# A change to a kernel

A Trainium2 kernel in raw Bass. Each change is traced through the code before it is run; then its result is given, and at the end why.

## The inputs

From the reference program:

~~~python
D_MODEL = 1024
BATCH = 1
SEQ = 2048
DEPTH = 1
DEC_BATCH = 8
DEC_SEQ = 4
PAST_LEN = 8192
PAGE_SIZE = 128
HEAD_DIM = 64
MIX_WIDTH = D_MODEL
ATTN_SCALE = HEAD_DIM ** -0.5
H_A = MIX_WIDTH // 4 // HEAD_DIM
HKV_A = H_A // 2
WIN_A = 128
H_C = MIX_WIDTH // 4 // HEAD_DIM
HKV_C = H_C
C_BRANCHES = ((128, 1), (512, 4), (2048, 16))
WIN_C_MAX = 2048
D_INNER_B = MIX_WIDTH // 2
SSM_HEAD_DIM = 64
H_B = D_INNER_B // SSM_HEAD_DIM
SSM_GROUPS = 2
D_STATE = 128
CONV_K = 4
CONV_DIM = D_INNER_B + 2 * SSM_GROUPS * D_STATE
SSD_CHUNK = 128
D_FF = 4 * D_MODEL
NUM_BUCKETS = 32
REL_MAX_DIST = 2048
BLOCK = 128
EPS = 1e-6
IN_SPLITS = (H_A * HEAD_DIM, HKV_A * HEAD_DIM, HKV_A * HEAD_DIM,
             H_C * HEAD_DIM, HKV_C * HEAD_DIM, HKV_C * HEAD_DIM,
             D_INNER_B, CONV_DIM, H_B)
IN_COLS = sum(IN_SPLITS)
kernel_name = "hymba_swa_ssd_dilated_decoder_step"
~~~

The reference program's inputs, by name, type and shape:

~~~text
x_prompt: float32 [1, 2048, 1024]
x_sample: float32 [8, 4, 1024]
cache_a_k: float32 [1, 8, 128, 2, 64]
cache_a_v: float32 [1, 8, 128, 2, 64]
cache_c_k: float32 [1, 8, 2048, 4, 64]
cache_c_v: float32 [1, 8, 2048, 4, 64]
state_ssm: float32 [1, 8, 8, 64, 128]
state_conv: float32 [1, 8, 3, 1024]
norm_mix_g: float32 [1, 1024]
w_in: float32 [1, 1024, 2824]
a_q_norm_g: float32 [1, 64]
a_k_norm_g: float32 [1, 64]
a_sinks: float32 [1, 4]
c_q_norm_g: float32 [1, 64]
c_k_norm_g: float32 [1, 64]
rel_bias: float32 [32, 8]
conv_w: float32 [1, 4, 1024]
conv_b: float32 [1, 1024]
dt_bias: float32 [1, 8]
a_log: float32 [1, 8]
d_skip: float32 [1, 8]
ssm_norm_g: float32 [1, 512]
w_out: float32 [1, 1024, 1024]
norm_mlp_g: float32 [1, 1024]
w_up: float32 [1, 1024, 4096]
w_down: float32 [1, 4096, 1024]
~~~

## The kernel

This version passes the check below. Parts that the changes do not touch are left out, as marked.

~~~python
from contextlib import ExitStack
import collections
import itertools
import math
import numpy as np
import concourse.bass as bass
from concourse import mybir
from concourse.alu_op_type import AluOpType as ALU
ACT = mybir.ActivationFunctionType
AX = mybir.AxisListType
F32 = mybir.dt.float32
F16 = mybir.dt.float16
BF16 = mybir.dt.bfloat16
P = 128
D = 1024
KT = D // P
SEQ, DEC_N, DEC_T = 2048, 8, 4
NS = DEC_N * DEC_T
TOK = SEQ + NS
NT = SEQ // P
HD = 64
# ... lines 22 to 28 left out
WS = 64.0
# ... lines 30 to 36 left out
class Alloc:
    def __init__(self, nc, ctx, stage, before=None):
        self.nc, self.ctx, self.stage, self.before = nc, ctx, stage, before
# ... lines 40 to 42 left out
    def sb(self, name, shape, dt=F32):
        return self.ctx.enter_context(self.nc.sbuf_tensor(f"{self.stage}_{name}", shape, dt))
    def ps(self, name, shape, dt=F32):
        return self.ctx.enter_context(self.nc.psum_tensor(f"{self.stage}_{name}", shape, dt))
    def sem(self, name):
        self.own.append(self.nc.alloc_semaphore(f"{self.stage}_{name}"))
        return self.own[-1]
    def sems(self, name, n):
        return [self.sem(f"{name}{i}") for i in range(n)]
# ... lines 52 to 64 left out
def spread(ap, shape):
    return ap.unsqueeze(len(ap.shape)).to_broadcast(shape)
def tokens(nc, io, before):
    with ExitStack() as ctx:
        a = Alloc(nc, ctx, "tok", before)
        BLOCKS = ((1024, 4, P), (SEQ, 1, NS), (1536, 4, P), (0, 4, P), (512, 4, P))
        NBK, SMP = len(BLOCKS), 1
        NTURN, NPROD, RW, RT = 2, 6, 4, 4
        u = a.sb("u", [P, 2, 2, KT, BW], F16)
        w_raw = a.sb("w_raw", [P, RW, TC])
        w_hi = a.sb("w_hi", [P, KT, TC], F16)
        w_lo = a.sb("w_lo", [P, KT, TC], F16)
        z_raw = a.sb("z_raw", [P, 2, 8, P])
# ... lines 78 to 83 stand in the diff
        ss = a.sb("ss", [P, 2, 4])
        rr = a.sb("rr", [P, 2, 4])
# ... lines 86 to 89 left out
        ident = a.sb("ident", [P, P])
        g_mix = a.sb("g_mix", [P, KT])
# ... lines 92 to 101 left out
        turned = [a.ps(f"turned{i}", [P, 512]) for i in range(NTURN)]
        prod = [a.ps(f"prod{i}", [P, 512]) for i in range(NPROD)]
        first_in, const_in, made, hot_in, lines_out, conv_in, conv_set, conv_kept, conv_out, g_ready = (
            a.sem(s) for s in ("first_in", "const_in", "made", "hot_in", "lines_out", "conv_in", "conv_set", "conv_kept", "conv_out", "g_ready"))
        w_in, x_in, z_in, z_out, u_out, tok_out = (
# ... lines 107 to 114 stand in the diff
            a.sem(s) for s in ("col_done", "col_taken", "tap", "conv_done", "silu_done", "col_out"))
        N_CONST = 6
        w_src = io["w_in"].rearrange("(k p) c -> p k c", p=P)
        def plan():
# ... lines 119 to 124 stand in the diff
                    yield "w", 0, k // 2, 0
# ... lines 126 to 142 stand in the diff
                        yield "prod", n, j, q
                        if todo and (j or q):
                            yield todo.pop(0)
                        if n == 2 and j < 3:
                            for i in range(8 + 3 * j + q, 9 + 3 * j + q):
                                if i < 16:
                                    yield "line", 0, i, 0
# ... lines 150 to 152 left out
        units = list(plan())
        tile_no, order, need, last_use = {}, {}, {}, {}
        counts = collections.Counter()
# ... lines 156 to 165 left out
        for kind, n, j, q in units:
# ... lines 167 to 173 left out
            elif kind == "prod":
                if q == 0:
                    tile_no[n, j] = len(tile_no)
                take_bank(("prod", n, j, q), taken)
            elif kind == "z":
                take_bank(("col", j), col_taken)
        def free(eng, *key):
# ... lines 181 to 188 stand in the diff
            return (512 * q, min(512, TC - 512 * q))
        with nc.Block() as block:
            @block.sync
            def _(sp):
                def load_x(n):
                    row, tiles, nt = BLOCKS[n]
# ... lines 195 to 200 stand in the diff
                        sp.wait_ge(wl_ready, k - RW + 1)
                    sp.dma_start(w_raw[:, k % RW, 0:QKV], w_src[:, k, 0:QKV]).then_inc(w_in[k % RW], 16)
                    sp.dma_start(w_raw[:, k % RW, QKV:TC], w_src[:, k, QKV + ZX:]).then_inc(w_in[k % RW], 16)
# ... lines 204 to 210 left out
                def store_u(n):
                    sp.wait_ge(ul_ready, turn_no[n, KT - 1] + 1)
# ... lines 213 to 218 stand in the diff
                    sp.wait_ge(tok_ready, t + 1)
                    sp.dma_start(io["tok"][row + j * P:row + j * P + nt, :], tok[0:nt, t % RT, :]).then_inc(tok_out[t % RT], 16)
# ... lines 221 to 225 left out
                sp.wait_ge(made, 1)
                sp.dma_start(table[0:32, :], io["rel_bias"]).then_inc(hot_in, 16)
                load_x(0)
# ... lines 229 to 234 stand in the diff
                for i, src in enumerate(("a_q_norm_g", "a_k_norm_g", "c_q_norm_g", "c_k_norm_g")):
# ... lines 236 to 242 left out
                store_line(0)
# ... lines 244 to 257 stand in the diff
                            store_u(n)
# ... lines 259 to 268 left out
                sp.dma_start(io["zs"].rearrange("(k p) t -> p k t", p=P)[:, :, SEQ:TOK], col_s[:, 0:4, :]).then_inc(col_out, 16)
                sp.dma_start(io["xc"].rearrange("(k p) t -> p k t", p=P)[:, :, SEQ:TOK], col_s[:, 4:12, :]).then_inc(col_out, 16)
                sp.wait_ge(conv_out, 16)
# ... lines 272 to 277 stand in the diff
                    sp.wait_ge(tok_out[i], 16 * len(range(i, 17, RT)))
            @block.gpsimd
            def _(pool):
                a.clear_last(pool)
                pool.memset(table[:, :], 1.0).then_inc(made, 1)
                pool.memset(eps[:, :], EPS).then_inc(made, 1)
# ... lines 284 to 289 left out
                for (n, j), t in tile_no.items():
                    nt = BLOCKS[n][2]
                    pool.wait_ge(head_scaled, t + 1)
                    pool.tensor_tensor(tok[0:nt, t % RT, 0:384], tok[0:nt, t % RT, 0:384], g_head[0:nt, 0:6, :].rearrange("p h d -> p (h d)"), ALU.mult)
                    pool.tensor_tensor(tok[0:nt, t % RT, 512:1024], tok[0:nt, t % RT, 512:1024],
                                       g_head[0:nt, 6:14, :].rearrange("p h d -> p (h d)"), ALU.mult).then_inc(tok_ready, 1)
# ... lines 296 to 298 left out
            def _(act):
                act.wait_ge(made, 2)
                act.preload_act_table_set("natural_log_exp_and_others")
                def rms(n):
# ... lines 303 to 309 stand in the diff
                    act.wait_ge(squared, tiles_before[n] + tiles)
                    act.activation(ss[0:nt, n % 2, 0:tiles], ss[0:nt, n % 2, 0:tiles], ACT.Ln, bias=eps[0:nt, :], scale=1.0 / D).then_inc(logged, 1)
                    act.wait_ge(logged, n + 1)
                    act.activation(rr[0:nt, n % 2, 0:tiles], ss[0:nt, n % 2, 0:tiles], ACT.Exp, scale=-0.5).then_inc(rms_ready, 1)
                def turn(n, k):
# ... lines 315 to 323 stand in the diff
                    bank, count = order["prod", n, j, q]
                    c0, w = cols(q)
# ... lines 326 to 328 left out
                    act.activation(tok[0:nt, t % RT, c0:c0 + w], bank[0:nt, 0:w], ACT.Copy, scale=1.0 / WS).then_inc(taken, 1)
                def heads(n, j):
                    t = tile_no[n, j]
                    nt = BLOCKS[n][2]
# ... lines 333 to 345 left out
                def col(c):
                    bank, _ = order["col", c]
# ... lines 348 to 350 left out
                    else:
                        act.activation(raw_s[:, c - 4, :, 3:7], bank[:, 0:NS].rearrange("p (n t) -> p n t", t=DEC_T), ACT.Copy,
                                       scale=1.0 / WS).then_inc(col_taken, 1)
                last_tile = last_z = None
                for kind, n, j, q in units:
                    if kind == "line" and j % 2:
                        act.wait_ge(line_done, j + 1)
                        if j >= 8:
# ... lines 359 to 367 stand in the diff
                        split_w(j)
# ... lines 369 to 385 left out
                    elif kind == "silu":
                        col(last_z)
                        heads(*last_tile)
                        act.wait_ge(conv_done, KT)
# ... lines 390 to 406 stand in the diff
                def head_sums(n, j):
                    t = tile_no[n, j]
                    nt = BLOCKS[n][2]
                    dve.wait_ge(taken, order["prod", n, j, 1][1])
                    if t:
                        dve.wait_ge(head_sum, t)
                    here = tok[0:nt, t % RT, :]
# ... lines 414 to 417 left out
                def head_scale(n, j):
                    t = tile_no[n, j]
                    nt = BLOCKS[n][2]
# ... lines 421 to 428 left out
                def conv(c):
# ... lines 430 to 435 left out
                    dst = col_s[:, c, :].rearrange("p (n t) -> p n t", t=DEC_T)
                    dve.tensor_scalar(dst, src[3], cw[:, k, 3:4], cb[:, k:k + 1], ALU.mult, ALU.add).then_inc(tap, 1)
                    for i in range(2):
                        dve.wait_ge(tap, 3 * k + i + 1)
                        dve.scalar_tensor_tensor(dst, src[i], cw[:, k, i:i + 1], dst, ALU.mult, ALU.add).then_inc(tap, 1)
                    dve.wait_ge(tap, 3 * k + 3)
                    dve.scalar_tensor_tensor(dst, src[2], cw[:, k, 2:3], dst, ALU.mult, ALU.add).then_inc(conv_done, 1)
                last_tile = last_z = None
                for kind, n, j, q in units:
                    if kind == "line" and j % 2 == 0:
                        dve.wait_ge(line_done, j + 1)
# ... lines 447 to 457 stand in the diff
                    elif kind == "pair":
# ... lines 459 to 462 left out
                    elif kind == "prod":
# ... lines 464 to 478 left out
            def _(pe):
# ... lines 480 to 492 stand in the diff
                    rows = slice(j * nt, (j + 1) * nt)
                    hi, lo = (u_of(n, part, k, BLOCKS[n][1] * nt)[:, rows] for part in range(2))
                    for i, (l, r) in enumerate(((hi, w_hi), (lo, w_hi), (hi, w_lo))):
                        last = pe.matmul(bank[0:nt, 0:w], l, r[:, k, c0:c0 + w], start=k == 0 and i == 0, stop=k == KT - 1 and i == 2, skip_group_check=True)
                    return last
                def pair():
                    for k in range(KT):
                        pe.wait_ge(ul_ready, turn_no[0, k] + 1)
# ... lines 501 to 524 left out
                for kind, n, j, q in units:
                    if kind == "line":
                        if j == 0:
                            pe.wait_ge(hot_in, 32)
                        free(pe, "line", j)
# ... lines 530 to 538 stand in the diff
                    elif kind == "prod":
                        one(n, j, q)
# ... lines 541 to 552 left out
def settle(nc, io, before):
    with ExitStack() as ctx:
        a = Alloc(nc, ctx, "settle", before)
        with nc.Block() as block:
            @block.gpsimd
            def _(pool):
# ... lines 559 to 561 left out
PIECES = (((0, 512),), ((512, 512),), ((1024, 512),), ((1536, 256), (1792, 288)))
NB = len(PIECES)
BW = 544
HF = 8
NDENSE, NSPARSE = 2, 6
def core(nc, io, before):
    with ExitStack() as ctx:
        a = Alloc(nc, ctx, "core", before)
        with ExitStack() as early:
            early.enter_context(nc.sbuf_tensor("core_pu", [P, 2, 2, KT, BW], F16))
            pu = before.left
            conv_raw = early.enter_context(nc.sbuf_tensor("core_conv_raw", [P, KT, 515], F32))
            col = early.enter_context(nc.sbuf_tensor("core_col", [P, 2, 4, 512], F32))
# ... lines 575 to 591 left out
        R, RW, AHEAD, XR = 5, 2, 2, 3
        ring = a.sb("ring", [P, R, 8, 2, P], F16)
        with ExitStack() as early:
            staged = early.enter_context(nc.sbuf_tensor("core_staged", [P, RW, 10 * P], F32))
        w_raw = [staged[:, i, 0:8 * P].rearrange("p (k c) -> p k c", c=P) for i in range(RW)]
        piece = a.sb("piece", [P, 10 * P])
# ... lines 598 to 606 stand in the diff
        sink = a.sb("sink", [P, 4])
        halo = a.sb("halo", [P, KT, 3])
        dense = [a.ps(f"dense{i}", [P, 512]) for i in range(NDENSE)]
        spare = [a.ps(f"spare{i}", [P, 512]) for i in range(NSPARSE)]
        kept_w = io["kept_w"]
# ... lines 612 to 619 stand in the diff
        y_done, y_act, y_dve, y_out, ys_out = a.sem("y_done"), a.sem("y_act"), a.sem("y_dve"), a.sems("y_out", 2), a.sem("ys_out")
        RQ, RK, RV, RO = 3, 3, 5, 4
# ... lines 622 to 632 left out
        turned, qk_hi, qk_ready, vh_ready, v_ready, s_done, top, maxed, neg_ready, p_ready, p_turned, hi_ready, lo_ready, o_done, o_ready = (
            a.sem(s) for s in ("turned", "qk_hi", "qk_ready", "vh_ready", "v_ready", "s_done", "top", "maxed", "neg_ready", "p_ready", "p_turned", "hi_ready",
                               "lo_ready", "o_done", "o_ready"))
# ... lines 636 to 657 left out
        rms = a.sb("rms", [P, 2, P])
# ... lines 659 to 667 left out
        yy_done, h_done, faded, state_ready, skipped, gated, sq_ready, g_done, g_log, rms_ready, m_ready, mh_ready, ml_ready = (
            a.sem(s) for s in ("yy_done", "h_done", "faded", "state_ready", "skipped", "gated", "sq_ready", "g_done", "g_log", "rms_ready", "m_ready",
                               "mh_ready", "ml_ready"))
# ... lines 671 to 720 left out
        pu_in, col_out = a.sems("pu_in", 2), a.sems("col_out", 2)
        col_done, col_taken, tap, conv_done, silu_done, conv_out, halo_set = (
            a.sem(s) for s in ("col_done", "col_taken", "tap", "conv_done", "silu_done", "conv_out", "halo_set"))
# ... lines 724 to 729 left out
        def width(b):
            return sum(w for _, w in PIECES[b])
        def pieces(b):
            return [(i, s - start(b), w) for i, (s, w) in enumerate(PIECES[b])]
# ... lines 734 to 839 left out
        units = list(plan())
        slot_of, slot_at, slot_free = {}, [], []
        order, bank_of, need, last_use = {}, {}, {}, {}
        counts = collections.Counter()
# ... lines 844 to 847 left out
        for kind, b, i, k in units:
# ... lines 849 to 857 left out
            if kind in ("out", "sum", "up", "down", "y", "tail"):
                for q, _, _ in pieces(b) if kind in ("out", "sum", "up", "down") else [(0, 0, 0)]:
                    order[kind, b, i, q] = counts[kind]
                    bank = counts["dense"] % NDENSE
                    bank_of[kind, b, i, q] = dense[bank]
                    counts[kind] += 1
                    counts["dense"] += 1
                    if kind in ("y", "tail"):
# ... lines 866 to 872 stand in the diff
            elif kind == "dt" and b:
# ... lines 874 to 931 left out
        y_no = {(kind, b, i): n + 1 for n, (kind, b, i) in enumerate((kind, b, i) for kind, b, i, _ in units if kind in ("y", "tail"))}
        y_count = {(b, i): n for n, (b, i) in enumerate((b, i) for kind, b, i, _ in units if kind == "y")}
        def free(eng, *key):
# ... lines 935 to 942 left out
        def raw_src(q):
# ... lines 944 to 946 left out
            if kind == "up":
# ... lines 948 to 950 left out
        def loads(q):
# ... lines 952 to 959 stand in the diff
                eng.wait_ge(y_out[y_count[b, i] % 2], 16 * (y_count[b, i] // 2))
            if kind == "tail" and i:
                eng.wait_ge(ys_out, 16)
# ... lines 963 to 968 left out
        with nc.Block() as block:
            @block.sync
            def _(sp):
# ... lines 972 to 994 left out
                def store_col(n, batch):
                    e = 3 * n + batch
                    sp.wait_ge(silu_done, e + 1)
                    dst = tiles_of[:, 4 * batch:4 * batch + 4, :] if batch < 2 else z_of
# ... lines 999 to 1022 left out
                        sp.dma_start(u[:, i, 2:6, 0:512], mix_of[i][:, 2:6, 0:512]).then_inc(mix_in, 16)
                def load_x(b, i):
# ... lines 1025 to 1036 stand in the diff
                    sp.dma_start(bias[:, BIAS_SLOT[kind], :, :], lines_at(io, kind, P - 1, [[LINE - 1, P], [P * LINE, 4], [1, 2 * P]])).then_inc(
                        bias_in[BIAS_SLOT[kind]], 16)
                def load_qkv(n):
                    kind, row, step, real, _ = att[n]
                    if n >= RQ:
                        sp.wait_ge(turned, n - RQ + 1)
# ... lines 1043 to 1046 left out
                def store_o(n):
                    kind, row, step, real, _ = att[n]
# ... lines 1049 to 1052 left out
                def load_chunk(c):
# ... lines 1054 to 1059 left out
                    cols = slice(c * P, (c + 1) * P)
# ... lines 1061 to 1274 left out
            def _(pool):
                a.clear_last(pool)
                pool.memset(dt_x[:, NT, :], 0.0).then_inc(ss_pool, 1)
                pool.memset(ones[:, :], 1.0).then_inc(made, 1)
                pool.memset(eps[:, :], EPS).then_inc(made, 1)
                pool.memset(v_hi[:, :, :, HD], 1.0).then_inc(made, 1)
                pool.memset(v_lo[:, :, :, HD], 0.0).then_inc(made, 1)
                pool.memset(state[:, 0, :], 0.0).then_inc(made, 1)
# ... lines 1283 to 1290 stand in the diff
                    pool.wait_ge(qkv_in[n % RQ], 16 * (n // RQ + 1))
# ... lines 1292 to 1342 left out
            def _(act):
# ... lines 1344 to 1350 left out
                def take_col(n, i):
                    bank = bank_of["col", n, i]
                    act.wait_ge(col_done, 12 * n + i + 1)
                    if i < KT:
# ... lines 1355 to 1362 left out
                        dst = conv_raw[:, i, 3:515]
                    else:
# ... lines 1365 to 1367 left out
                        dst = col[:, e % 2, i - KT, :]
                    act.activation(dst, bank[:, :], ACT.Copy, scale=1.0 / WS).then_inc(col_taken, 1)
                def silu(n, batch):
                    e = 3 * n + batch
                    if batch < 2:
                        act.wait_ge(conv_done, KT * n + 4 * batch + 4)
                    else:
                        act.wait_ge(col_taken, 12 * n + 12)
                    here = col[:, e % 2, :, :]
                    act.activation(here, here, ACT.Silu).then_inc(silu_done, 1)
                    act.preload_act_table_set("natural_log_exp_and_others")
# ... lines 1379 to 1393 stand in the diff
                                act.wait_ge(r2_ready, order["up", b - 1, 31, len(PIECES[b - 1]) - 1] + 1)
                            dst = ssum
                        else:
# ... lines 1397 to 1403 stand in the diff
                        act.wait_ge(total_done, n + 1)
                        act.activation(rs[:, off:off + w], bank_of["sum", b, 0, q][:, 0:w], ACT.Ln, bias=eps[:, :], scale=1.0 / D).then_inc(total_log, 1)
                    act.wait_ge(total_log, order["sum", b, 0, len(PIECES[b]) - 1] + 1)
                    w = width(b)
                    act.activation(rs[:, 0:w], rs[:, 0:w], ACT.Exp, scale=-0.5).then_inc(rs_ready, 1)
                    for i in range(KT):
                        act.wait_ge(un_ready, KT * b + i + 1)
                        act.activation(u[:, 0, i, 0:w], r2[:, i % 2, 0:w], ACT.Copy).then_inc(uh_ready, 1)
                def up(b, f):
# ... lines 1413 to 1575 left out
            def _(dve):
                def split(q):
                    if q < len(slot_at) and raw(q):
                        n = raw_no[q]
# ... lines 1580 to 1585 stand in the diff
                    def low(i):
                        dve.wait_ge(uh_ready, KT * b + i + 1)
                        dve.tensor_tensor(u[:, 1, i, 0:w], r2[:, i % 2, 0:w], u[:, 0, i, 0:w], ALU.subtract).then_inc(ul_ready, 1)
                    for i in range(KT):
                        if b or i >= 2:
                            dve.wait_ge(ul_ready, KT * b + i - 1)
                        dve.scalar_tensor_tensor(r2[:, i % 2, 0:w], h[:, i, 0:w], g[:, i:i + 1], rs[:, 0:w], ALU.mult, ALU.mult).then_inc(un_ready, 1)
                        if i:
                            low(i - 1)
                    low(KT - 1)
                def up(b, f):
# ... lines 1597 to 1605 left out
                def down(b, i):
                    for q, off, w in pieces(b):
# ... lines 1608 to 1611 left out
                        here = h[:, i % KT, off:off + w]
                        dve.scalar_tensor_tensor(here, bank_of["down", b, i, q][:, 0:w], HS * HS / WS, here, ALU.mult, ALU.add).then_inc(down_added, 1)
# ... lines 1614 to 1870 left out
                def sampled(kind, n, j):
# ... lines 1872 to 1913 left out
                    elif kind == "se":
# ... lines 1915 to 1924 left out
                        dve.tensor_tensor(so_lo[:, :, :], so[:, :, :], so_hi[:, :, :], ALU.subtract).then_inc(smp_step, 1)
                def turn(t):
                    dve.wait_ge(jh_ready, t + 1)
                    dve.tensor_tensor(j_lo[:, :, :], spare[2][:, :].rearrange("p (a c) -> p a c", c=P), j_hi[:, :, :], ALU.subtract).then_inc(jl_ready, 1)
                for kind, b, i, k in units:
# ... lines 1930 to 1936 stand in the diff
                    elif kind == "up":
                        up(b, i)
                    elif kind == "down":
                        down(b, i)
# ... lines 1941 to 1959 left out
            def _(pe):
# ... lines 1961 to 1970 left out
                def thrice(bank, w, k, hi, lo, first, last):
                    for j, (part, s) in enumerate(((0, hi), (0, lo), (1, hi))):
                        ins = pe.matmul(bank, w[:, k, part, :], s, start=first and j == 0, stop=last and j == 2, skip_group_check=True)
                    return ins
                def channels(n, i, half):
# ... lines 1976 to 1979 left out
                    w_s = weights("col", n, i)
                    for kk in range(4 * half, 4 * half + 4):
                        last = thrice(bank_of["col", n, i][:, :], w_s, kk, pu[:, n % 2, 0, kk, 0:512], pu[:, n % 2, 1, kk, 0:512], kk == 0, kk == KT - 1)
                    if half:
# ... lines 1984 to 2001 stand in the diff
                        bank = begin("sum", b, 0, q)
                        pe.wait_ge(summed, (KT - 1) * (b + 1))
                        pe.matmul(bank[:, 0:w], ones[:, 0:P], ssum[:, off:off + w], start=True, stop=True).then_inc(total_done, 1)
                def up(b, f):
                    if f == 0:
                        side = [(0, *piece) for piece in pieces(b)] if len(pieces(b)) == NDENSE else [(j, *pieces(b)[0]) for j in range(NDENSE)]
# ... lines 2008 to 2018 left out
                    w_s = weights("up", b, f)
# ... lines 2020 to 2024 left out
                def down(b, i):
                    w_s = weights("down", b, i)
# ... lines 2027 to 2286 left out
                for kind, b, i, k in units:
# ... lines 2288 to 2309 left out
                    elif kind == "turn":
                        turn(b)
                    elif kind in ("sq", "split", "sk", "sx", "sv", "se"):
                        sampled(kind, b, i)
    return a
# ... lines 2315 to 2320 stand in the diff
def bucket(d):
# ... lines 2322 to 2381 left out
    io = {k: nc.dram_tensor(f"in_{k}", v.shape, mybir.dt.from_np(v.dtype), kind="ExternalInput").ap() for k, v in arrays.items()}
    for k, shape in OUTS.items():
        io[k] = nc.dram_tensor(f"out_{k}", shape, F32, kind="ExternalOutput").ap()
    for k, (shape, dt) in SCRATCH.items():
        io[k] = nc.dram_tensor(f"scratch_{k}", shape, dt).ap()
# ... lines 2387 to 2393 left out
    last, prompt, sample = slice(SEQ - WIN, SEQ), slice(0, SEQ), slice(SEQ, TOK)
# ... lines 2395 to 2403 left out
~~~

## The check

Each version is built for the chip and then run in the instruction-level simulator with its race detector on. The run must end, and the outputs must be finite and agree with the reference within bounds. A version can fail by a data race, a semaphore race, a deadlock, NaN or inf, wrong values, a read of memory that it has not written, or a refusal by the build. The simulator fills memory that was never written with NaN and refuses most reads of bytes that still belong to an earlier tile. The race detector takes semaphore waits and drains, with what follows from them, as order. Queue order serves between TensorE's matmuls and transposes, except in the row-tile case below; on another engine it does not order a compute instruction's write after an earlier compute instruction's read, whatever the distance. It also counts as data races, when nothing orders them, two engines on one PSUM bank and 32-partition quadrant, reads included; two matmuls from different row tiles of one tiling mode into one bank and quadrant; and two Pool instructions in which different Q7 cores both read or both write the same 16 partitions, the cores being counted from each operand's start partition. A wait on an engine's compute instruction covers its earlier compute instructions. Most reads of SBUF or PSUM bytes last written under another tensor's name are refused, padding included.

## Change 1, to the kernel above

~~~diff
--- before.py
+++ after.py
@@ -78,6 +78,9 @@
         z_w = a.sb("z_w", [P, 2, 8, 2, P], F16)
         x = a.sb("x", [P, 2, 4, D])
         junk = a.sb("junk", [P, D], BF16)
+        xs = a.sb("xs", [P, 2, 512])
+        un = a.sb("un", [P, 2, 512])
+        rb = a.sb("rb", [P, 512])
         u_s = a.sb("u_s", [P, 2, KT, NS], F16)
         tok = a.sb("tok", [P, RT, TC])
         sq = a.sb("sq", [P, 14, HD])
@@ -107,8 +110,10 @@
             a.sems("w_in", RW), [a.sems(f"x_in{i}", 4) for i in range(2)], a.sems("z_in", 2), a.sems("z_out", 2), a.sems("u_out", 2), a.sems("tok_out", RT))
         wh_ready, wl_ready, zh_ready, zl_ready = (a.sem(s) for s in ("wh_ready", "wl_ready", "zh_ready", "zl_ready"))
         line_done, line_dve, line_act = a.sem("line_done"), a.sem("line_dve"), a.sem("line_act")
-        squared, logged, rms_ready, normed, turn_done, uh_ready, ul_ready, us_ready = (
-            a.sem(s) for s in ("squared", "logged", "rms_ready", "normed", "turn_done", "uh_ready", "ul_ready", "us_ready"))
+        squared, logged, rms_ready, turn_done, uh_ready, ul_ready, us_ready = (
+            a.sem(s) for s in ("squared", "logged", "rms_ready", "turn_done", "uh_ready", "ul_ready", "us_ready"))
+        spread_done, rb_ready, xs_ready, un_ready, xs_out = (
+            *(a.sem(s) for s in ("spread_done", "rb_ready", "xs_ready", "un_ready")), a.sems("xs_out", 2))
         prod_done, taken, head_sq, head_sum, head_log, head_rms, head_scaled, tok_ready = (
             a.sem(s) for s in ("prod_done", "taken", "head_sq", "head_sum", "head_log", "head_rms", "head_scaled", "tok_ready"))
         col_done, col_taken, tap, conv_done, silu_done, col_out = (
@@ -119,6 +124,7 @@
             for i in range(8):
                 yield "line", 0, i, 0
             yield "rms", 0, 0, 0
+            yield "spread", 0, 0, 0
             for k in range(KT):
                 yield "turn", 0, k, 0
                 if k % 2:
@@ -126,17 +132,20 @@
             for k in range(4, KT):
                 yield "w", 0, k, 0
             yield "pair", 0, 0, 0
-            todo = [("rms", 1, 0, 0)] + [("turn", 1, k, 0) for k in range(KT)] + [("rms", 2, 0, 0)] + [("turn", 2, k, 0) for k in range(KT)] + [("rms", 3, 0, 0)]
+            todo = [("rms", 1, 0, 0), ("rms", 2, 0, 0), None, ("spread", 1, 0, 0)] + [("turn", 1, k, 0) for k in range(KT)]
+            todo += [("spread", 2, 0, 0)] + [("turn", 2, k, 0) for k in range(KT)] + [("rms", 3, 0, 0)]
             for n, j in [(0, 2), (0, 3), (1, 0)]:
                 for q in range(3):
                     yield "prod", n, j, q
                     for _ in range(3 if n == 0 else 2):
                         if todo:
-                            yield todo.pop(0)
+                            unit = todo.pop(0)
+                            if unit:
+                                yield unit
             assert not todo
             c = 0
             for n in range(2, NBK):
-                todo = [("turn", n + 1, k, 0) for k in range(KT)] if n + 1 < NBK else []
+                todo = [("spread", n + 1, 0, 0)] + [("turn", n + 1, k, 0) for k in range(KT)] if n + 1 < NBK else []
                 todo += [("rms", n + 2, 0, 0)] if n + 2 < NBK else []
                 for j in range(4):
                     for q in range(3):
@@ -181,8 +190,20 @@
             if key in need:
                 eng.wait_ge(*need[key])
         turn_no = {(n, k): i for i, (n, k) in enumerate((n, k) for kind, n, k, _ in units if kind == "turn")}
+        turned_no = {(kind, n, k): i for i, (kind, n, k) in enumerate((kind, n, k) for kind, n, k, _ in units if kind in ("turn", "spread"))}
+        turned_as = list(turned_no)
         u_no = {n: i for i, n in enumerate(n for n in range(NBK) if n != SMP)}
         tiles_before = {n: sum(BLOCKS[i][1] for i in range(n)) for n in range(NBK)}
+        def turned_free(eng, kind, n, k):
+            i = turned_no[kind, n, k] - NTURN
+            if i >= 0:
+                was, m, j = turned_as[i]
+                if was == "spread":
+                    eng.wait_ge(rb_ready, m + 1)
+                else:
+                    eng.wait_ge(xs_ready, turn_no[m, j] + 1)
+        def x_loads(n, j):
+            return 16 * sum(1 for i in range(n % 2, n + 1, 2) if BLOCKS[i][1] > j)
         def u_of(n, part, k, w):
             return u_s[:, part, k, 0:w] if n == SMP else u[:, u_no[n] % 2, part, k, 0:w]
         def cols(q):
@@ -195,6 +216,7 @@
                     for j in range(tiles):
                         if n >= 2:
                             sp.wait_ge(turn_done, turn_no[n - 2, KT - 1] + 1)
+                            sp.wait_ge(squared, tiles_before[n - 1])
                         sp.dma_start(x[0:nt, n % 2, j, :], io["x"][row + j * P:row + j * P + nt, :]).then_inc(x_in[n % 2][j], 16)
                 def load_w(k):
                     if k >= RW:
@@ -213,6 +235,11 @@
                     s = BLOCKS[n][0]
                     for part in range(2):
                         sp.dma_start(io["u"][part, :, :, s:s + 512], u[:, u_no[n] % 2, part, :, 0:512]).then_inc(u_out[u_no[n] % 2], 16)
+                def store_x(n, k):
+                    i = turn_no[n, k]
+                    s, w = BLOCKS[n][0], BLOCKS[n][1] * BLOCKS[n][2]
+                    sp.wait_ge(xs_ready, i + 1)
+                    sp.dma_start(io["xt"][:, k, s:s + w], xs[:, i % 2, 0:w]).then_inc(xs_out[i % 2], 16)
                 def store_tok(n, j):
                     t = tile_no[n, j]
                     row, _, nt = BLOCKS[n]
@@ -229,6 +256,9 @@
                 sp.dma_start(ident[:, :], io["ident"]).then_inc(first_in, 16)
                 sp.dma_start(g_mix[:, :], io["norm_mix_g"]).then_inc(first_in, 16)
                 for k in range(KT):
+                    if k >= RW:
+                        store_x(0, 2 * (k - RW))
+                        store_x(0, 2 * (k - RW) + 1)
                     load_w(k)
                 load_x(1)
                 load_x(2)
@@ -244,14 +274,17 @@
                 store_line(1)
                 last_tile = None
                 for kind, n, j, q in units:
-                    if kind == "prod" and q == 0:
+                    if kind == "prod" and q == 2:
                         if last_tile is None:
                             store_tok(0, 0)
                             store_tok(0, 1)
                         else:
                             store_tok(*last_tile)
                         last_tile = (n, j)
-                    elif kind == "turn" and n and j == KT - 1:
+                    elif kind == "turn" and n:
+                        store_x(n, j)
+                        if j < KT - 1:
+                            continue
                         if n + 2 < NBK:
                             load_x(n + 2)
                         if n != SMP and u_no[n] < 2:
@@ -272,6 +305,7 @@
                 sp.wait_ge(col_out, 32)
                 sp.wait_ge(lines_out, 64)
                 for i in range(2):
+                    sp.wait_ge(xs_out[i], 16 * len(turn_no) // 2)
                     sp.wait_ge(z_out[i], 16 * 6)
                     sp.wait_ge(u_out[i], 32)
                 for i in range(RT):
@@ -303,7 +337,7 @@
                     _, tiles, nt = BLOCKS[n]
                     for j in range(tiles):
                         t = tiles_before[n] + j
-                        act.wait_ge(x_in[n % 2][j], 16 * sum(1 for i in range(n % 2, n + 1, 2) if BLOCKS[i][1] > j))
+                        act.wait_ge(x_in[n % 2][j], x_loads(n, j))
                         if t:
                             act.wait_ge(squared, t)
                         act.activation(junk[0:nt, :], x[0:nt, n % 2, j, :], ACT.Square, accum_out=ss[0:nt, n % 2, j:j + 1]).then_inc(squared, 1)
@@ -315,9 +349,19 @@
                     i = turn_no[n, k]
                     w = BLOCKS[n][1] * BLOCKS[n][2]
                     act.wait_ge(turn_done, i + 1)
+                    if i >= 2:
+                        act.wait_ge(xs_out[i % 2], 16 * (i // 2))
+                    act.activation(xs[:, i % 2, 0:w], turned[turned_no["turn", n, k] % NTURN][:, 0:w], ACT.Copy).then_inc(xs_ready, 1)
                     if n != SMP and u_no[n] >= 2 and k == 0:
                         act.wait_ge(u_out[u_no[n] % 2], 32)
-                    act.activation(u_of(n, 0, k, w), turned[i % NTURN][:, 0:w], ACT.Copy, scale=g_mix[:, k:k + 1]).then_inc(uh_ready, 1)
+                    act.wait_ge(un_ready, i + 1)
+                    act.activation(u_of(n, 0, k, w), un[:, i % 2, 0:w], ACT.Copy).then_inc(uh_ready, 1)
+                def give_factors(n):
+                    w = BLOCKS[n][1] * BLOCKS[n][2]
+                    act.wait_ge(spread_done, n + 1)
+                    if n:
+                        act.wait_ge(un_ready, turn_no[n - 1, KT - 1] + 1)
+                    act.activation(rb[:, 0:w], turned[turned_no["spread", n, 0] % NTURN][:, 0:w], ACT.Copy).then_inc(rb_ready, 1)
                 def take(n, j, q):
                     t = tile_no[n, j]
                     nt = BLOCKS[n][2]
@@ -359,9 +403,9 @@
                             act.wait_ge(lines_out, 32)
                         act.activation(line[:, j // 4 % 2, j % 4, :], order["line", j][0][:, 0:LINE], ACT.Copy).then_inc(line_act, 1)
                     elif kind == "rms":
-                        if n == 0:
-                            act.wait_ge(first_in, 32)
                         rms(n)
+                    elif kind == "spread":
+                        give_factors(n)
                     elif kind == "turn":
                         turn(n, j)
                     elif kind == "w":
@@ -390,17 +434,24 @@
                         act.activation(col_s[:, :, :], col_s[:, :, :], ACT.Silu).then_inc(silu_done, 1)
             @block.vector
             def _(dve):
-                def norm(n):
-                    _, tiles, nt = BLOCKS[n]
-                    dve.wait_ge(rms_ready, n + 1)
-                    for j in range(tiles):
-                        dve.tensor_scalar(x[0:nt, n % 2, j, :], x[0:nt, n % 2, j, :], rr[0:nt, n % 2, j:j + 1], None, ALU.mult).then_inc(normed, 1)
+                def low(n, k):
+                    i = turn_no[n, k]
+                    w = BLOCKS[n][1] * BLOCKS[n][2]
+                    dve.wait_ge(uh_ready, i + 1)
+                    dve.tensor_tensor(u_of(n, 1, k, w), un[:, i % 2, 0:w], u_of(n, 0, k, w), ALU.subtract).then_inc(ul_ready, 1)
                 def turn(n, k):
                     i = turn_no[n, k]
                     w = BLOCKS[n][1] * BLOCKS[n][2]
-                    dve.wait_ge(uh_ready, i + 1)
-                    dve.scalar_tensor_tensor(u_of(n, 1, k, w), turned[i % NTURN][:, 0:w], g_mix[:, k:k + 1], u_of(n, 0, k, w),
-                                             ALU.mult, ALU.subtract).then_inc(ul_ready, 1)
+                    dve.wait_ge(xs_ready, i + 1)
+                    dve.wait_ge(rb_ready, n + 1)
+                    if i >= 2:
+                        dve.wait_ge(ul_ready, i - 1)
+                    dve.scalar_tensor_tensor(un[:, i % 2, 0:w], xs[:, i % 2, 0:w], g_mix[:, k:k + 1], rb[:, 0:w],
+                                             ALU.mult, ALU.mult).then_inc(un_ready, 1)
+                    if k:
+                        low(n, k - 1)
+                    if k == KT - 1:
+                        low(n, k)
                 def split_w(k):
                     dve.wait_ge(wh_ready, k + 1)
                     dve.scalar_tensor_tensor(w_lo[:, k, :], w_raw[:, k % RW, :], WS, w_hi[:, k, :], ALU.mult, ALU.subtract).then_inc(wl_ready, 1)
@@ -447,11 +498,9 @@
                         if j >= 8:
                             dve.wait_ge(lines_out, 32)
                         dve.tensor_copy(line[:, j // 4 % 2, j % 4, :], order["line", j][0][:, 0:LINE]).then_inc(line_dve, 1)
-                    elif kind == "rms":
-                        if n == 0:
+                    elif kind == "turn":
+                        if n == j == 0:
                             dve.wait_ge(first_in, 32)
-                        norm(n)
-                    elif kind == "turn":
                         turn(n, j)
                     elif kind == "w":
                         split_w(j)
@@ -480,13 +529,20 @@
                 def turn(n, k):
                     i = turn_no[n, k]
                     _, tiles, nt = BLOCKS[n]
-                    if i >= NTURN:
-                        pe.wait_ge(ul_ready, i - NTURN + 1)
+                    turned_free(pe, "turn", n, k)
                     for j in range(tiles):
                         if k == 0:
-                            pe.wait_ge(normed, tiles_before[n] + j + 1)
-                        last = pe.transpose(turned[i % NTURN][:, j * nt:(j + 1) * nt], x[0:nt, n % 2, j, k * P:(k + 1) * P], ident[0:nt, 0:nt])
+                            pe.wait_ge(x_in[n % 2][j], x_loads(n, j))
+                        last = pe.transpose(turned[turned_no["turn", n, k] % NTURN][:, j * nt:(j + 1) * nt], x[0:nt, n % 2, j, k * P:(k + 1) * P], ident[0:nt, 0:nt])
                     last.then_inc(turn_done, 1)
+                def spread_factors(n):
+                    _, tiles, nt = BLOCKS[n]
+                    turned_free(pe, "spread", n, 0)
+                    pe.wait_ge(rms_ready, n + 1)
+                    for j in range(tiles):
+                        last = pe.matmul(turned[turned_no["spread", n, 0] % NTURN][:, j * nt:(j + 1) * nt], rr[0:nt, n % 2, j:j + 1].to_broadcast([nt, P]),
+                                         ident[0:nt, 0:nt], start=True, stop=True)
+                    last.then_inc(spread_done, 1)
                 def thrice(bank, n, j, k, q):
                     nt = BLOCKS[n][2]
                     c0, w = cols(q)
@@ -530,9 +586,11 @@
                         head, i = j % 4 if j < 4 else 4 + j % 4, max(j // 4 - 1, 0)
                         pe.matmul(order["line", j][0][:, 0:LINE], table[:, head:head + 1].to_broadcast([33, P]), hot[:, i * LINE:(i + 1) * LINE],
                                   start=True, stop=True).then_inc(line_done, 1)
+                    elif kind == "spread":
+                        if n == 0:
+                            pe.wait_ge(first_in, 32)
+                        spread_factors(n)
                     elif kind == "turn":
-                        if n == j == 0:
-                            pe.wait_ge(first_in, 32)
                         turn(n, j)
                     elif kind == "pair":
                         pair()
@@ -598,9 +656,8 @@
         with ExitStack() as early:
             soft = early.enter_context(nc.sbuf_tensor("core_soft", [P, 10 * P], F32))
         halves = a.sb("halves", [P, 2, 10 * P], F16)
-        x = a.sb("x", [P, XR, 5, P])
+        x = a.sb("x", [P, XR, BW])
         ident = a.sb("ident", [P, P])
-        ident_w = a.sb("ident_w", [P, P])
         ones = a.sb("ones", [P, 256])
         g = a.sb("g", [P, KT])
         eps = a.sb("eps", [P, 1])
@@ -612,8 +669,8 @@
         const_in, ident_in, taps_in, made, mix_in = (a.sem(s) for s in ("const_in", "ident_in", "taps_in", "made", "mix_in"))
         raw_in, ring_in, kept, x_in = a.sems("raw_in", RW), a.sems("ring_in", R), a.sems("kept", R), a.sems("x_in", XR)
         hi_split, lo_split = a.sem("hi_split"), a.sem("lo_split")
-        out_done, out_sq, summed, total_done, total_log, rs_ready = (
-            a.sem(s) for s in ("out_done", "out_sq", "summed", "total_done", "total_log", "rs_ready"))
+        out_done, out_added, out_sq, summed, total_done, total_log, rs_ready = (
+            a.sem(s) for s in ("out_done", "out_added", "out_sq", "summed", "total_done", "total_log", "rs_ready"))
         un_ready, uh_ready, ul_ready = a.sem("un_ready"), a.sem("uh_ready"), a.sem("ul_ready")
         up_done, r_ready, r2_ready, rh_ready, rl_ready, down_done, down_added = (
             a.sem(s) for s in ("up_done", "r_ready", "r2_ready", "rh_ready", "rl_ready", "down_done", "down_added"))
@@ -866,7 +923,7 @@
                         counts["act" if i % 2 else "dve"] += 1
                         free = (y_act, counts["act"]) if i % 2 else (y_dve, counts["dve"])
                     else:
-                        free = ({"out": out_sq, "sum": total_log, "up": r_ready, "down": down_added}[kind], counts[kind])
+                        free = ({"out": out_added, "sum": total_log, "up": r_ready, "down": down_added}[kind], counts[kind])
                     claim((kind, b, i, q), f"dense{bank}", *free)
                 if kind in ("out", "up", "down"):
                     slot_free.append(({"out": out_done, "up": up_done, "down": down_done}[kind], counts[kind]))
@@ -952,8 +1009,6 @@
             return sum(1 for j in range(q % R, q + 1, R) if not raw(j))
         def stores(q):
             return sum(1 for j in range(q % R, q + 1, R) if raw(j))
-        def tiles(b, off, w):
-            return [(t, t * P - off, min(P, width(b) - t * P)) for t in range(off // P, -(-(off + w) // P))]
         def y_at(eng, kind, b, i):
             eng.wait_ge(y_done, y_no[kind, b, i])
             if kind == "y" and y_count[b, i] >= 2:
@@ -1025,12 +1080,9 @@
                     n = KT * b + i
                     if n >= XR:
                         bb, ii = (n - XR) // KT, (n - XR) % KT
-                        sp.wait_ge(out_done, order["out", bb, ii, len(PIECES[bb]) - 1] + 1)
+                        sp.wait_ge(out_added, order["out", bb, ii, len(PIECES[bb]) - 1] + 1)
                     s, w = start(b), width(b)
-                    cols = slice(i * P, (i + 1) * P)
-                    sp.dma_start(x[:, n % XR, 0:4, :], io["x"][s:s + 512, cols].rearrange("(t p) c -> p t c", p=P)).then_inc(x_in[n % XR], 16)
-                    if w > 512:
-                        sp.dma_start(x[0:w - 512, n % XR, 4, :], io["x"][s + 512:s + w, cols]).then_inc(x_in[n % XR], 16)
+                    sp.dma_start(x[:, n % XR, 0:w], io["xt"][:, i, s:s + w]).then_inc(x_in[n % XR], 16)
                 def load_bias(kind):
                     if kind == 0:
                         sp.wait_ge(top, 16)
@@ -1283,8 +1335,6 @@
                 pool.memset(conv_raw[:, :, 0:3], 0.0).then_inc(halo_set, 1)
                 pool.wait_ge(taps_in, 32)
                 pool.tensor_scalar(cw_last[:, :], cw[:, :, 3], 1.0 / WS, None, ALU.mult).then_inc(halo_set, 1)
-                pool.wait_ge(ident_in, 16)
-                pool.tensor_scalar(ident_w[:, :], ident[:, :], WS, None, ALU.mult).then_inc(made, 1)
                 pool.wait_ge(made, 1)
                 def split_v(n):
                     kind, _, _, real, _ = att[n]
@@ -1379,15 +1429,7 @@
                 def out(b, i):
                     for q, off, w in pieces(b):
                         n = order["out", b, i, q]
-                        bank = bank_of["out", b, i, q]
-                        act.wait_ge(out_done, n + 1)
-                        if b:
-                            act.wait_ge(y_done, y_no["y", b - 1, i])
-                        if b == i == 0:
-                            act.wait_ge(conv_done, KT * 4)
-                            for j in range(2):
-                                act.wait_ge(col_out[j], 16 * 6)
-                        act.activation(h[:, i, off:off + w], bank[:, 0:w], ACT.Copy, scale=1.0 / WS)
+                        act.wait_ge(out_added, n + 1)
                         if i == 0:
                             if b and q == 0:
                                 act.wait_ge(total_done, order["sum", b - 1, 0, len(PIECES[b - 1]) - 1] + 1)
@@ -1397,7 +1439,7 @@
                             if q == 0 and i >= 3:
                                 act.wait_ge(summed, (KT - 1) * b + i - 2)
                             dst = r[:, i % 2, :]
-                        act.activation(dst[:, off:off + w], bank[:, 0:w], ACT.Square, scale=1.0 / WS).then_inc(out_sq, 1)
+                        act.activation(dst[:, off:off + w], h[:, i, off:off + w], ACT.Square).then_inc(out_sq, 1)
                 def norm(b):
                     for q, off, w in pieces(b):
                         n = order["sum", b, 0, q]
@@ -1580,6 +1622,19 @@
                         dve.wait_ge(hi_split, n + 1)
                         dve.scalar_tensor_tensor(ring[:, q % R, :, 1, :], w_raw[n % RW], WS, ring[:, q % R, :, 0, :],
                                                  ALU.mult, ALU.subtract).then_inc(lo_split, 1)
+                def out(b, i):
+                    for q, off, w in pieces(b):
+                        n = order["out", b, i, q]
+                        if b:
+                            dve.wait_ge(y_done, y_no["y", b - 1, i])
+                        if b == i == 0:
+                            dve.wait_ge(conv_done, KT * 4)
+                            for j in range(2):
+                                dve.wait_ge(col_out[j], 16 * 6)
+                        dve.wait_ge(x_in[(KT * b + i) % XR], 16 * ((KT * b + i) // XR + 1))
+                        dve.wait_ge(out_done, n + 1)
+                        dve.scalar_tensor_tensor(h[:, i, off:off + w], bank_of["out", b, i, q][:, 0:w], 1.0 / WS, x[:, (KT * b + i) % XR, off:off + w],
+                                                 ALU.mult, ALU.add).then_inc(out_added, 1)
                 def norm(b):
                     w = width(b)
                     dve.wait_ge(rs_ready, b + 1)
@@ -1930,7 +1985,9 @@
                     if kind in ("out", "up", "down"):
                         for j in range(AHEAD + 1) if kind == "out" and b == i == 0 else (AHEAD,):
                             split(slot_of[kind, b, i] + j)
-                    if kind == "sum":
+                    if kind == "out":
+                        out(b, i)
+                    elif kind == "sum":
                         norm(b)
                     elif kind == "col" and k and i < KT:
                         conv(b, i)
@@ -1984,18 +2041,13 @@
                         last.then_inc(col_done, 1)
                 def out(b, i):
                     if i == 0:
-                        pe.wait_ge(made, 6)
+                        pe.wait_ge(made, 5)
                         pe.wait_ge(mix_in, 32 * (b + 3))
-                    n = KT * b + i
-                    here = [KT * bb + ii for bb in range(b + 1) for ii in range(KT) if KT * bb + ii <= n and (KT * bb + ii) % XR == n % XR]
-                    pe.wait_ge(x_in[n % XR], 16 * sum(2 if j // KT == NB - 1 else 1 for j in here))
                     w_s = weights("out", b, i)
                     for q, off, w in pieces(b):
                         bank = begin("out", b, i, q)
-                        for j, (t, at, rows) in enumerate(tiles(b, off, w)):
-                            pe.matmul(bank[:, at:at + rows], x[0:rows, n % XR, t, :], ident_w[0:rows, 0:rows], start=j == 0, stop=False, skip_group_check=True)
                         for kk in range(KT):
-                            last = thrice(bank[:, 0:w], w_s, kk, u[:, 0, kk, off:off + w], u[:, 1, kk, off:off + w], False, kk == KT - 1)
+                            last = thrice(bank[:, 0:w], w_s, kk, u[:, 0, kk, off:off + w], u[:, 1, kk, off:off + w], kk == 0, kk == KT - 1)
                         last.then_inc(out_done, 1)
                 def total(b):
                     for q, off, w in pieces(b):
@@ -2315,6 +2367,7 @@
 def build(nc, io):
     io["u"] = nc.dram_tensor("scratch_u", (2, P, KT, SEQ), F16).ap()
     io["kept_w"] = nc.dram_tensor("scratch_kept_w", (84, P, 8 * 2 * P), F16).ap()
+    io["xt"] = nc.dram_tensor("scratch_xt", (P, KT, TOK), F32).ap()
     last = None
     for stage in (tokens, settle, core):
         last = stage(nc, io, last)
~~~

### Trace

1. Hunks in order.
- tokens adds `xs` and `un` (2x512 F32 each) and `rb` (512 F32). It swaps `normed` for `spread_done, rb_ready, xs_ready, un_ready` and the pair `xs_out`.
- The plan gains "spread" units and moves `rms` 2 earlier. `turned_free` and `x_loads` are new. `load_x` gains a `squared` wait.
- `store_x` writes `io["xt"]`, and `store_tok` moves from q==0 to q==2.
- ACT copies `turned` to `xs` and `rb`, and `un` to u high. DVE computes `un` and u low. PE transposes raw x and broadcasts `rr` by matmul.
- core: `x` becomes [P,3,544] read from `xt`. `ident_w` goes and `made` drops from 6 to 5. The residual add moves to DVE with `out_added`, and ACT squares from `h`.

2. `turned` banks. The order is spread0=0, turn(0,0)=1, turn(0,1)=2, and so on, bank i%2. For turn(0,1), `turned_free` names entry 0 and waits `rb_ready` 1. For turn(0,2) it names turn(0,0) and waits `xs_ready` 1. For spread1 (index 9) it names index 7, turn(0,6), and waits `xs_ready` 7. Only ACT now reads these banks, and both semaphores are incremented by the reading instruction, so bank reuse is ordered.

3. Slots of `xs`. At i=2 ACT waits `xs_out[0]` 16, which is store 0. The other reader is DVE's `un` instruction for i=0, and ACT already waited `un_ready` 1 inside turn 0. At i=39 the wait is 16*19=304 on `xs_out[1]`, and earlier odd stores number 19. The final wait is 16*40//2=320, and each parity has 20 stores. Store i+2 cannot issue before store i lands, so no partial counts mix.

4. Slots of `un` and `rb`. At i, DVE waits `ul_ready` i-1, so low(i-2) is complete. That low had waited `uh_ready` i-1, so ACT's read is done too. `rb` is rewritten for n after `un_ready` of turn(n-1,7), its last reader. At k=7, low(6) and then low(7) run, and the latter waits `uh_ready`, whose ACT copy needs only `un_ready` already given. `ul_ready` therefore still reaches turn number plus one.

5. Could SP's stores and weight loads deadlock at the start? SP runs loads 0..3, stores 0,1, load 4 (`wl_ready` 1), stores 2,3, load 5 (2), stores 4,5, load 6 (3), stores 6,7, load 7 (4). DVE's w0 follows turn 1, w1 turn 3, w2 turn 5, w3 turn 7. Turn 3 needs store 1, turn 5 needs store 3, turn 7 needs store 5. Each is issued before the load whose wait depends on that turn. Turn(1,0) needs store 6, also issued before load 7. No cycle.

6. Plan counts. The first todo has 4+8+1+8+1=22 entries against 9+9+6=24 pops, so the assert holds. For n=2 there are 10 entries and 11 places, for n=3 nine. `load_x(2)` needs 8 turns and `squared` 4, both from block 0. `load_x(3)` sits at SP's turn(1,7) and `rms` 3 comes much later, after turn(2,7).

7. Does `store_tok` at q==2 block a needed `store_x`? At prod(0,2,2), SP has already stored turns (1,0) and (1,1). It then waits `tok_ready` 2. ACT can do turns (1,2) and (1,3) without further stores, and (1,4) needs store (1,2). Tile (0,1)'s head work must be done by prod(0,2,2). The exact lines of that unit are left out. The silu branch runs `heads(*last_tile)`, showing a deferral until a following unit, and the move to q==2 leaves a whole tile for it. No printed line makes a cycle.

8. x, `rr` and `ss`. x is no longer rewritten by DVE. PE and ACT only read it, each after `x_in`; for n=3, tile 0 counts 32 and the others 16, as `x_loads` gives. Reload waits cover both readers: `turn_done` for PE, `squared` of `tiles_before[n-1]` for ACT. `rms` 2 rewrites `rr[:,0]` after ACT has waited `spread_done` 1, and that PE read waited `rms_ready` 1, which also covers the Exp's read of `ss`. `rms` 3 follows spread1 and `rms` 4 follows spread2.

9. Spread matmul. Stationary `rr[...].to_broadcast([nt,P])` and moving `ident[0:nt,0:nt]` give out[p,c]=rr[c], F32 in a bank. Each matmul is a complete group, so clearing bits under neighbouring columns harms nothing; the PSUM page of the Trainium skill says the clear leaves data intact. PE waits `first_in` 32 before its first ident read, and DVE does so before `g_mix`.

10. Space. The printed tokens tensors add up, with TC=1288: u 34816, w_raw, w_hi, w_lo and tok 82432, z_raw and z_w 16384, x 32768, junk 2048, u_s 1024, sq 3584, small 608. That is 173664, and with 10240 new bytes 183904. The left-out tensors (line, hot, g_head, col_s and others) cannot be totalled exactly; an estimate near 24 KB leaves it under about 208 KiB. Core shrinks by 1152+512 bytes.

11. `xt`. Columns j*nt of `turned` are tokens row+j*nt, so `xt[p,k,token]` is the raw feature k*128+p. Blocks cover 0..2047 and 2048..2079. Core reads [:, i, s:s+w], at most 1536..2079, within width 544. Tokens' SP ends only after all `xs_out`, before core begins. Every byte read has been written.

12. Core residual. The bank holds WS times the product, started at kk==0 j==0 with `start` true. DVE does bank/WS + x, where the old code put WS*x in the bank and divided. One operand is in PSUM and one in SBUF, which is legal. DVE waits `x_in` 16*(n//3+1), one DMA per slot, and `load_x` waits `out_added` of n-3, its only reader. The bank's claim is freed by `out_added` as well.

13. `h`. Could DVE's first write race with the old col or pu users? It waits `conv_done` 32, `col_out` 96 on both parities and `out_done` 1, covering DVE, the stores with ACT's silu, and PE's pu reads. Later blocks wait `y_done` for PE's read. ACT's Square reads `h` after `out_added`. Before DVE's `down` rewrites it, DVE has waited `rs_ready`, an ACT instruction later than the squares. ACT's lost waits for `r` and `ssum` arrive through `out_added`.

14. DVE now blocks at "out" until PE finishes. PE's inputs there are splits two units ahead, done before `out` in DVE's loop, and bank releases from earlier units. SP's call place for `load_x` is left out. `made` has five increments left (ones, eps, v_hi, v_lo, state) and PE waits 5. The ident wait that pool carried is gone; PE's direct ident wait is in left-out lines, and the attention transposes need ident independently of `ident_w`.

15. Nothing printed fails. The riskiest new access is the `xs` ring shared by ACT, DVE and SP's store. It closes with `act.wait_ge(xs_out[i % 2], 16 * (i // 2))` plus ACT's own `un_ready` wait. Residual risk is a deadlock in left-out placements, or tokens' space. The forecast is a pass.

Verdict before the run: it passes the check (chance of passing: 82 in 100).

### Result

The version passed the check. It also gave the right result on a Trainium2 chip.

## Why change 1 passed

A near version failed with a data race:

~~~text
PsumBankConflict: PSUM bank conflict (core 0): DVE READ(tok_turned1) and the earlier Activation READ(tok_turned1) both use PSUM bank 1, partitions 0-31, and nothing orders them: the earlier instruction is Activation instruction #12 and engine DVE is only synchronized with Activation instructions through #11.
Prior Instruction I-416 : ACT Activation wait:S[tok_turn_done]>=1 out=[dt.float32@tok_xs_set:[[1024, 128], [1, 512]]] in=[dt.float32@tok_turned1_set:[[512, 128], [1, 512]], 0, 1, 0] func=ActivationFunctionType.Copy  update:S[tok_xs_ready]++1
[cut]
~~~

From that version to this one:

~~~diff
--- before.py
+++ after.py
@@ -203,5 +203,4 @@
                 else:
                     eng.wait_ge(xs_ready, turn_no[m, j] + 1)
-                    eng.wait_ge(un_ready, turn_no[m, j] + 1)
         def x_loads(n, j):
             return 16 * sum(1 for i in range(n % 2, n + 1, 2) if BLOCKS[i][1] > j)
@@ -276,5 +275,5 @@
                 last_tile = None
                 for kind, n, j, q in units:
-                    if kind == "prod" and q == 0:
+                    if kind == "prod" and q == 2:
                         if last_tile is None:
                             store_tok(0, 0)
@@ -444,9 +443,9 @@
                     i = turn_no[n, k]
                     w = BLOCKS[n][1] * BLOCKS[n][2]
-                    dve.wait_ge(turn_done, i + 1)
+                    dve.wait_ge(xs_ready, i + 1)
                     dve.wait_ge(rb_ready, n + 1)
                     if i >= 2:
                         dve.wait_ge(ul_ready, i - 1)
-                    dve.scalar_tensor_tensor(un[:, i % 2, 0:w], turned[turned_no["turn", n, k] % NTURN][:, 0:w], g_mix[:, k:k + 1], rb[:, 0:w],
+                    dve.scalar_tensor_tensor(un[:, i % 2, 0:w], xs[:, i % 2, 0:w], g_mix[:, k:k + 1], rb[:, 0:w],
                                              ALU.mult, ALU.mult).then_inc(un_ready, 1)
                     if k:
~~~

The easiest place to break is a `turned` bank once ACT has to copy the raw transpose out to `xs` and DVE has to form `un` from the same values. In the passing version DVE runs `dve.wait_ge(xs_ready, i + 1)` and reads `xs[:, i % 2, 0:w]`. ACT is therefore the only reader of `turned`, and `eng.wait_ge(xs_ready, turn_no[m, j] + 1)` is enough for PE to reuse a bank that held a transpose.

The near version waited for `turn_done` and `rb_ready` but not for `xs_ready`, then read `turned[...]` in `dve.scalar_tensor_tensor`. Entry 0 of `turned_no` is the spread and turn(0,0) is entry 1, hence `tok_turned1`. The prior instruction I-416 is ACT's copy to `tok_xs`, waiting `turn_done` 1. DVE was synchronized with ACT through #11 only, likely the `rb` copy behind `rb_ready`, and the `xs` copy is #12. The DVE instruction is cut from the message; it is likely that `scalar_tensor_tensor`.

The message states the rule: two engines on one bank and partitions 0-31 need an order. The Trainium skill's PSUM page says the same of trn2, reads against reads included. The near version's extra `un_ready` wait guarded bank reuse by PE, not this pair of readers.

The trace in hindsight. The forecast was right. Step 2 decided it: "Only ACT now reads these banks", with reuse ordered by `xs_ready` and `rb_ready`. Steps 3 and 4 close the `xs`, `un` and `rb` reuse that the new path brings. Step 15 ranked the `xs` ring as riskiest, while the near run shows the shared `turned` bank to be the fragile place. Recounted: 40 turns, 304 and 320 on `xs_out`, 22 entries against 24 pops, 183904 bytes printed, five `made` increments. Step 7 (head deferral), step 10 (the 24 KB estimate) and step 14 (ident wait, `load_x` placement) rested on left-out lines or a guess; the pass settles that the space fits, that no deadlock occurs and that no race was reported there.

To carry over. When a change gives a PSUM bank filled by PE a consumer on a second engine, check that the two engines' accesses are ordered even if both only read. Having the second engine wait for the first one's SBUF copy and read that copy removes the conflict.
